# A change to a kernel

A Trainium2 kernel in raw Bass. Each change is traced through the code before it is run; then its result is given, and at the end why.

## The inputs

From the reference program:

~~~python
D_MODEL = 1024
BATCH = 1
SEQ = 512
DEPTH = 1
CHUNK = 64
Q_BLOCK = 128
SB_HEADS = 8
SB_HD = 64
SB_DIM = SB_HEADS * SB_HD
ML_HEADS = 4
ML_HD = 128
ML_DIM = ML_HEADS * ML_HD
CONV_W = 4
MEM_LEN = 256
MEM_HEADS = 4
MEM_HD = 128
MEM_DIM = MEM_HEADS * MEM_HD
N_BRANCH = 3
N_KEYS = 128
N_EXPERTS = N_KEYS * N_KEYS
PEER_HEADS = 8
PEER_QDIM = 256
PEER_HALF = PEER_QDIM // 2
PEER_TOPK = 16
PEER_BLOCK = 128
EPS = 1e-6
IN_COLS = 3 * SB_DIM + 3 * ML_DIM + 2 * ML_HEADS + ML_DIM + MEM_DIM + N_BRANCH * D_MODEL
kernel_name = "hybrid_stickbreak_mlstm_memxattn_peer"
_drawn_inputs = setup_inputs
def setup_inputs(seed: int = 0) -> dict:
    key = jax.random.key(seed)
    ks = jax.random.split(key, 26)
    def nrm(k, shape, scale):
        return jax.random.normal(k, shape, jnp.float32) * scale
    L = DEPTH
    return {
        "x": nrm(ks[0], (BATCH, SEQ, D_MODEL), 1.0),
        "mem": nrm(ks[1], (BATCH, MEM_LEN, D_MODEL), 1.0),
        "g_mix": 1.0 + nrm(ks[2], (L, D_MODEL), 0.1),
        "w_in": nrm(ks[3], (L, D_MODEL, IN_COLS), D_MODEL ** -0.5),
        "b_igate": nrm(ks[4], (L, ML_HEADS), 0.1),
        "b_fgate": 3.0 + nrm(ks[5], (L, ML_HEADS), 0.5),
        "conv_w": nrm(ks[6], (L, CONV_W, 2 * ML_DIM), 0.5),
        "conv_b": nrm(ks[7], (L, 2 * ML_DIM), 0.02),
        "ml_norm_g": 1.0 + nrm(ks[8], (L, ML_HD), 0.1),
        "mem_norm_g": 1.0 + nrm(ks[9], (L, D_MODEL), 0.1),
        "w_mem_kv": nrm(ks[10], (L, D_MODEL, 2 * MEM_DIM), D_MODEL ** -0.5),
        "q_norm_g": 1.0 + nrm(ks[11], (L, MEM_HD), 0.1),
        "k_norm_g": 1.0 + nrm(ks[12], (L, MEM_HD), 0.1),
        "w_sb_o": nrm(ks[13], (L, SB_DIM, D_MODEL), SB_DIM ** -0.5),
        "w_ml_o": nrm(ks[14], (L, ML_DIM, D_MODEL), ML_DIM ** -0.5),
        "w_mem_o": nrm(ks[15], (L, MEM_DIM, D_MODEL), MEM_DIM ** -0.5),
        "b_gate": nrm(ks[16], (L, N_BRANCH * D_MODEL), 0.1),
        "w_out": nrm(ks[17], (L, D_MODEL, D_MODEL), D_MODEL ** -0.5),
        "g_ffn": 1.0 + nrm(ks[18], (L, D_MODEL), 0.1),
        "w_peer_q": nrm(ks[19], (L, D_MODEL, PEER_HEADS * PEER_QDIM), D_MODEL ** -0.5),
        "peer_k1": nrm(ks[20], (L, PEER_HEADS, N_KEYS, PEER_HALF), PEER_HALF ** -0.5),
        "peer_k2": nrm(ks[21], (L, PEER_HEADS, N_KEYS, PEER_HALF), PEER_HALF ** -0.5),
        "peer_u": nrm(ks[22], (L, N_EXPERTS, D_MODEL), D_MODEL ** -0.5),
        "peer_v": nrm(ks[23], (L, N_EXPERTS, D_MODEL), 0.5),
    }
def setup_inputs(seed=0):
    import zlib
    import numpy as np
    out = dict(_drawn_inputs(seed))
    spreads = {}
    factors = {'b_igate': 64.0, 'conv_b': 3.348, 'q_norm_g': 3.16, 'k_norm_g': 3.259}
    for name, (base, spread) in spreads.items():
        noise = np.random.default_rng([zlib.crc32(name.encode()), seed]).standard_normal(out[name].shape)
        drawn = base * np.exp(spread * noise) if base else spread * noise
        out[name] = __import__('jax').numpy.asarray(drawn.astype(out[name].dtype))
    for name, factor in factors.items():
        out[name] = (out[name] * factor).astype(out[name].dtype)
    return out
~~~

## The kernel

This version passes the check below. Parts that the changes do not touch are left out, as marked.

~~~python
from contextlib import ExitStack
import concourse.bass as bass
import numpy as np
from concourse import mybir
F32 = mybir.dt.float32
F32R = mybir.dt.float32r
BF16 = mybir.dt.bfloat16
U32 = mybir.dt.uint32
ALU = mybir.AluOpType
ACT = mybir.ActivationFunctionType
AX = mybir.AxisListType
P = 128
T = 512
TT = T // P
D = 1024
KD = D // P
# ... lines 17 to 21 left out
HD = 128
BANK = 512
# ... lines 24 to 38 left out
RING, N_PRE = 0, NKEYS
# ... lines 40 to 44 left out
SPREAD = 128.0
KEEP = 1.0 - 1.0 / SPREAD
I_T, I_IF, I_N, I_KV, I_G, I_BR, I_OUT, I_PQ = 4, 20, 21, 37, 41, 65, 77, 85
# ... lines 48 to 54 left out
DVE_LOW = (0, 1, I_IF + 1) + tuple(I_KV + d for d in (1, 3, 5, 7)) + (I_PQ - 1,)
# ... lines 56 to 78 left out
C_MIX, C_MEM, C_FFN, C_BGATE, C_CONVW, C_CONVB, C_MLG, C_QG, C_KG, NCOLS = 0, 8, 16, 24, 48, 80, 88, 89, 90, 91
def at_least(eng, sem, value):
    if isinstance(value, int) and value <= 0:
        return
    eng.wait_ge(sem, value)
def build(nc, A, out, gates_dram, pre_dram, acts_dram):
    ctx = ExitStack()
    with ctx:
        def sb(name, cols, dt=F32, rows=P):
            return ctx.enter_context(nc.sbuf_tensor(name, [rows, cols], dt))
        def sem(name):
            return ctx.enter_context(nc.semaphore(name))
        ident = sb("ident", P)
        neg_tri = sb("neg_tri", P)
        neg_ones = sb("neg_ones", P)
        iota_top = sb("iota_top", TOPK)
# ... lines 95 to 100 stand in the diff
        rstd = sb("rstd", 64)
        key_cols = sb("key_cols", 32)
        den = sb("den", 32)
        STORE = 52240
        place = {}
        def carve(name, at, size, dt=F32):
            assert at + size <= STORE, (name, at + size)
            with ExitStack() as held:
                if at:
                    held.enter_context(nc.sbuf_tensor("before_" + name, [P, at], F32))
                place[name] = held.enter_context(nc.sbuf_tensor(name, [P, size], dt))
            return place[name][:, :]
# ... lines 113 to 155 left out
        gate_s = carve("gate_s", 45072, 4096)
        merged_r = carve_r("merged_r", 30720, 8192)
        h_res = carve("h_res", 0, 4096)
# ... lines 159 to 166 stand in the diff
        act_stage = carve("act_stage", 34816, 2048)
        qryT = carve("qryT", 26624, 2048)
        keysT = carve("keysT", 28672, 2048)
# ... lines 170 to 186 left out
        xs3 = xs.rearrange("p (t d) -> p t d", d=D)
        mems3 = mems.rearrange("p (t d) -> p t d", d=D)
# ... lines 189 to 191 left out
        mr4 = parts(memT_r, KD, MEM)
        gr4 = parts(merged_r, KD, T)
        hr4 = parts(hT_r, KD, T)
# ... lines 195 to 200 stand in the diff
        wx4 = w_x.rearrange("p (s w c) -> p s w c", s=2, w=2)
        projT3 = projT.rearrange("p (g t) -> p g t", t=T)
        projR3 = projT_r.rearrange("p (g t) -> p g t", t=T)
# ... lines 204 to 231 left out
        S_X, S_Q, S_K, S_ML, S_H = 0, 6, 22, 30, 46
# ... lines 233 to 250 left out
        vr = vraw.rearrange("p (s c) -> p s c", c=D)
# ... lines 252 to 265 left out
        def bank(b, n=1):
            return ps[:, b * BANK:(b + n) * BANK]
        def block_bank(k):
            return bank(k + 1 if k < KD - 2 else k - 5)
# ... lines 270 to 278 left out
        def slot_of(n):
            if isinstance(n, int) and 2 <= n < 4:
                return wy4[:, n - 2]
            return wx4[:, n - I_PQ] if isinstance(n, int) and I_PQ <= n < I_PQ + 2 else wr4[:, n % 2]
# ... lines 283 to 285 left out
        row_out, row_in, if_in = sem("row_out"), sem("row_in"), sem("if_in")
# ... lines 287 to 300 left out
        h_scaled_act, h_factors = sem("h_scaled_act"), sem("h_factors")
        proj_out, n_out, pq_out, h_out, out_tile = sem("proj_out"), sem("n_out"), sem("pq_out"), sem("h_out"), sem("out_tile")
# ... lines 303 to 305 left out
        y_hi, y_lo, m_hi, m_lo = sem("y_hi"), sem("y_lo"), sem("m_hi"), sem("m_lo")
# ... lines 307 to 320 left out
        qkT_done, qkT_out = sem("qkT_done"), sem("qkT_out")
        ms_ready, mmax_ready, mexp_ready, mp_ready, mpT_done, mpT_out, my_done, my_out = (
            sem("ms_ready"), sem("mmax_ready"), sem("mexp_ready"), sem("mp_ready"), sem("mpT_done"),
# ... lines 324 to 329 stand in the diff
        oh_ready, e2_ready, gate_done, gate_out = sem("oh_ready"), sem("e2_ready"), sem("gate_done"), sem("gate_out")
        block_stored = [sem(f"block_stored{s}") for s in range(2)]
        act_stored = [sem(f"act_stored{s}") for s in range(4)]
# ... lines 333 to 348 left out
        def wait_low_u(eng, n):
            if isinstance(n, int) and n < N_TOP:
                at_least(eng, u_lo, n + 1)
# ... lines 352 to 355 left out
        def _(pool):
# ... lines 357 to 359 left out
            pool.memset(eps_col[:, :], EPS).then_inc(const_set, 1)
# ... lines 361 to 377 left out
            def low_ws(base, count):
                def four(o, m):
                    for q in range(m):
# ... lines 381 to 383 left out
                        pool.tensor_tensor(wr4[:, n % 2, 1, :], raw3[:, n % 4, :], wr4[:, n % 2, 0, :].bitcast(F32),
                                           ALU.subtract).then_inc(w_lo_ready, 1)
# ... lines 386 to 390 left out
            def low_one(n):
                pool.tensor_tensor(slot_of(n)[:, 1, :], raw3[:, n % 4, :], slot_of(n)[:, 0, :].bitcast(F32),
                                   ALU.subtract).then_inc(w_lo_ready, 1)
            for side in range(2):
                for k in range(KD):
                    n = side * KD + k
                    pool.wait_ge(xT_hi, n + 1)
                    pool.tensor_scalar(x_scaled[:, n, :], side_of(xr4[:, 0], k, side).bitcast(F32), SPREAD - 1.0, 1.0,
                                       ALU.mult, ALU.mult).then_inc(x_far, 1)
            for n in range(2, 6):
                pool.wait_ge(w_hi_ready, n)
                at_least(pool, item_done, n - 3)
# ... lines 403 to 406 left out
                low_ws(n, 1)
            low_ws(I_G + GATES_IN_KV, 14)
            for h in range(MLH):
# ... lines 410 to 417 stand in the diff
                s_ = slot_of(n)
                pool.tensor_tensor(s_[:, 1, :], raw3[:, n % 4, :], s_[:, 0, :].bitcast(F32),
                                   ALU.subtract).then_inc(w_lo_ready, 1)
            low_ws(I_PQ + 4, ITEMS - I_PQ - 4)
# ... lines 422 to 424 left out
            for n in range(N_TOP):
                pool.wait_ge(u_hi, n + 1)
                pool.tensor_tensor(u2[n % 4][:, 1, :], u_raw[n % 4], u2[n % 4][:, 0, :].bitcast(F32),
                                   ALU.subtract).then_inc(u_lo, 1)
        @block.sync
        def _(sp):
# ... lines 431 to 437 left out
            sp.dma_start(cols[:, :], A["cols"]).then_inc(params_in, 16)
# ... lines 439 to 450 left out
            load_item(4, 0)
            load_item(5, 1)
            sp.wait_ge(rstd_made, 1)
# ... lines 454 to 461 stand in the diff
                for s in range(4):
                    load_item(i * 4 + s, s, 1 - I_T, 3)
            sp.wait_ge(rows_made, 1)
            sp.dma_start(acts_dram[0, 0:4, :], r_max).then_inc(row_out, 16)
            loaded = I_KV - 1
            for m in range(24):
                while loaded <= gate_at(m) + 4:
# ... lines 469 to 475 stand in the diff
                    sp.wait_ge(s_ready, MLH)
                    sp.dma_start(xa3, A["x"].rearrange("(t p) d -> p t d", p=P)).then_inc(xa_in, 16)
                sp.wait_ge(pre_out, m + 1)
# ... lines 479 to 483 left out
            def load_pre(p):
                at_least(sp, br_used if p < 8 else gated, 2 * p - (6 if p < 8 else 14))
                sp.dma_start(gate_s3[:, p % 4, :], pre_dram[p]).then_inc(pre_back[p % 4], 16)
            for p in range(4):
                load_pre(p)
# ... lines 489 to 496 stand in the diff
                        load_item(i * 4 + (I_OUT + s), (I_OUT + s) % 4, 1, made_by_dve)
            load_items(I_OUT, I_PQ, MIX_LOW)
            for n in range(I_PQ, I_PQ + 4):
                load_item(n, n % 4)
            sp.wait_ge(h_out, 2 * TT)
            sp.dma_start(keysT3, A["keysT"]).then_inc(keys_in, 16)
            load_items(I_PQ + 4, ITEMS, len(DVE_LOW))
# ... lines 504 to 507 left out
            def load_v(n, s):
                at_least(sp, v_lo, n - 3)
# ... lines 510 to 514 left out
            def load_g(c, s):
                at_least(sp, w_full, (c - 1) * CH)
                for b in range(0, NBLK, NBLK // 2):
                    part_of_g(c, s, b)
            def load_act(n, s):
                at_least(sp, w_full, n - 3)
                sp.dma_start(ai3[:, s, :], acts_dram[n]).then_inc(act_back[s], 16)
# ... lines 522 to 527 left out
            def spill(n, s):
                sp.wait_ge(gelu_done, n + 1)
                sp.dma_start(acts_dram[n], as3[:, s, :]).then_inc(act_stored[s], 16)
# ... lines 531 to 581 left out
            for t in range(TT - 1):
                sp.wait_ge(flushed, t + 1)
                sp.dma_start(out[t * P:(t + 1) * P, :], h3[:, t, :]).then_inc(stored, 16)
            for h in range(2):
                c_ = slice(h * BANK, (h + 1) * BANK)
                sp.wait_ge(flushed, TT + h)
                sp.dma_start(out[(TT - 1) * P:TT * P, c_], h3[:, TT - 1, c_]).then_inc(stored, 16)
            sp.wait_ge(stored, 16 * (TT + 1))
        @block.tensor
        def _(pe):
# ... lines 592 to 750 left out
            def half(h):
# ... lines 752 to 851 left out
            for h in range(NH):
# ... lines 853 to 866 left out
                at_least(pe, my_out, h)
# ... lines 868 to 871 left out
            def branch(b):
                pe.wait_ge(y_hi, b + 1)
                for i in range(4):
# ... lines 875 to 879 left out
                    for w in range(2):
                        if w:
                            take_item(b * 4 + n, MIX_LOW)
                            if i == 0:
                                pe.wait_ge(y_lo, b + 1)
# ... lines 885 to 896 left out
            for b in range(2):
                pe.wait_ge(m_lo, 2 + 2 * b)
                for j in range(4):
                    n = I_OUT + 4 * b + j
                    if n < I_PQ - 2:
                        n_item(n, n % 2, j, 4 * b, gr4, TT, made=(m_hi, m_lo) if b == 0 else (None, None))
            def out_part(j, t, high_done=None):
                n = I_OUT + 4 + j
                for w in range(2):
                    for k in range(2):
                        ins = pe.matmul(bank(4 + t), gr4[:, w, 2 * j + k, t * P:(t + 1) * P],
                                        wr4[:, n % 2, w, k * BANK:(k + 1) * BANK],
# ... lines 909 to 912 left out
            take_item(I_PQ - 2)
            out_part(2, 0)
            out_part(2, 1)
            take_item(I_PQ - 1)
# ... lines 917 to 921 left out
            out_part(3, 3, hi_used).then_inc(item_done, 1)
            def turn_block(t, k):
                ins = turn(block_bank(k)[:, t * P:(t + 1) * P], hs3[:, t, k * P:(k + 1) * P])
# ... lines 925 to 940 stand in the diff
                pe.wait_ge(pq_out, g + 1)
                at_least(pe, score_out, g - 1)
                for t in range(TT):
# ... lines 944 to 947 left out
            def query_part(n, w, k):
                return pe.matmul(bank(query_bank(n)), wx4[:, n, w, k * P:(k + 1) * P], hr4[:, w, k, :],
                                 start=k + w == 0, stop=k == KD - 1 and w == 1, skip_group_check=True)
            high_ready(I_PQ + 1)
            for k in range(KD):
                if 2 <= k < 4:
                    pe.wait_ge(hT_out, k - 1)
                    for t in range(TT):
                        turn_block(t, KD - 4 + k)
                pe.wait_ge(hT_hi, k + 1)
# ... lines 958 to 961 left out
                if k == 2:
                    take_item(I_PQ)
                if k >= 2:
                    pe.wait_ge(hT_out, k - 1)
                    query_part(0, 1, k - 2)
            pe.wait_ge(hT_out, KD)
            query_part(0, 1, KD - 2)
            query_part(0, 1, KD - 1).then_inc(item_done, 1)
            take_item(I_PQ + 1)
# ... lines 971 to 973 left out
            for n in range(1, 4):
                if n > 1:
                    t_item(I_PQ + n, I_PQ + n, query_bank(n), hr4)
# ... lines 977 to 980 left out
            for n in range(4, 16):
                pe.wait_ge(pq_out, n - 3)
                t_item(I_PQ + n, I_PQ + n, query_bank(n), hr4)
# ... lines 984 to 986 left out
            def turn_lists(t):
                pe.wait_ge(list_ready, t + 1)
                at_least(pe, list_out, t)
# ... lines 990 to 992 left out
            def up(n, s, first=0, last=16):
                for i in range(first, last):
                    k, w = i // 2, i % 2
                    if i == 0:
                        wait_low_u(pe, n)
                        at_least(pe, gelu_done, n - 1)
# ... lines 999 to 1017 left out
            pe.wait_ge(hT_out, KD)
# ... lines 1019 to 1070 left out
        def _(act):
            steps = [0]
            def link(ins):
                steps[0] += 1
                ins.then_inc(act_step, 1)
                act.wait_ge(act_step, steps[0])
# ... lines 1077 to 1079 left out
            for dst, src in ((tri_r, neg_tri[:, :]), (ones_r, neg_ones[:, :]), (ident_bf, ident[:, :]), (mask_bf, mask)):
                act.activation(dst, src, ACT.Copy).then_inc(sb_consts, 1)
# ... lines 1082 to 1087 left out
            def high_w(n, q, back=2):
# ... lines 1089 to 1092 left out
                act.activation(slot_of(n)[:, 0, :], raw3[:, q, :], ACT.Copy, scale=KEEP).then_inc(w_hi_ready, 1)
            def high_x(k, side):
                act.wait_ge(turned, side * KD + k // 2 * 2 + 2)
                act.activation(side_of(xr4[:, 0], k, side), x_part(k, side), ACT.Copy,
                               scale=cols[:, C_MIX + k:C_MIX + k + 1]).then_inc(xT_hi, 1)
# ... lines 1098 to 1101 left out
            act.activation(wr4[:, 1, 0, :], raw3[:, 1, :], ACT.Copy, scale=KEEP).then_inc(w_one_hi, 1)
# ... lines 1103 to 1109 left out
            act.activation(roots[:, 0:TT], sums[:, 0:TT], ACT.Sqrt, bias=eps_col[:, :],
                           scale=1.0 / D).then_inc(rooted, 1)
            high_w(3, 3, back=4)
            def mem_high(k):
                act.wait_ge(turned, 2 * KD + k + 2)
                for i in (k, k + 1):
                    act.activation(mr4[:, 0, i, :], mem_part(i), ACT.Copy,
                                   scale=cols[:, C_MEM + i:C_MEM + i + 1]).then_inc(memT_hi, 1)
                for i in (k, k + 1):
                    act.wait_ge(memT_hi, i + 1)
                    act.activation(mem_scaled[:, i, :], mr4[:, 0, i, :].bitcast(F32), ACT.Copy,
                                   scale=SPREAD - 1.0).then_inc(mem_far, 1)
# ... lines 1122 to 1128 left out
            act.activation(roots[:, TT:S_Q], sums[:, TT:S_Q], ACT.Sqrt, bias=eps_col[:, :],
                           scale=1.0 / D).then_inc(rooted, 1)
# ... lines 1131 to 1160 left out
            act.activation(roots[:, S_Q:S_ML], sums[:, S_Q:S_ML], ACT.Sqrt, bias=eps_col[:, :],
                           scale=1.0 / HD).then_inc(qk_rooted, 1)
# ... lines 1163 to 1174 left out
            def hi_part(h):
                act.wait_ge(keep_ready, h + 1)
                act.activation(lkr[0][h % 2], lk[h % 2], ACT.Copy).then_inc(keep_hi, 1)
# ... lines 1178 to 1184 left out
            def split_high(h):
                act.activation(projR3[:, h, :], projT3[:, 8 + h, :], ACT.Copy, scale=1.0 / SPREAD).then_inc(ml_split_hi, 1)
                act.activation(projR3[:, 4 + h, :], projT3[:, 12 + h, :], ACT.Copy, scale=KEEP).then_inc(ml_split_hi, 1)
            act.wait_ge(silu_done, 8)
            act.preload_act_table_set("natural_log_exp_and_others")
            for p in range(PAIRS):
# ... lines 1191 to 1198 left out
                if p == 0:
                    act.wait_ge(rows_made, 1)
                    act.activation(r_m, r_m, ACT.Exp, scale=-1.0).then_inc(thr_made, 1)
                if p < PAIRS - 1:
                    split_high(p)
            for h in range(MLH):
                act.wait_ge(d_ready, h + 1)
                act.activation(ew[h], ew[h], ACT.Exp, scale=-1.0).then_inc(e_ready, 1)
# ... lines 1207 to 1212 left out
            for h in range(NH):
                act.wait_ge(qkT_done, h + 1)
                act.activation(mem_qT3[:, h, :], bank(h), ACT.Copy, scale=qg_scaled[:, 0:1]).then_inc(qkT_out, 1)
            act.wait_ge(qkT_done, NH + 1)
            act.activation(mem_kT, bank(4, 2), ACT.Copy, scale=cols[:, C_KG:C_KG + 1]).then_inc(qkT_out, 1)
            act.wait_ge(ml_squared, 1)
            act.activation(roots[:, S_ML:S_H], sums[:, S_ML:S_H], ACT.Sqrt, bias=eps_col[:, :],
                           scale=1.0 / HD).then_inc(ml_factors, 1)
            act.wait_ge(y_out, PAIRS)
            act.activation(y_r[:, 0:2048], y_sbT, ACT.Copy, scale=1.0 / SPREAD).then_inc(y_hi, 1)
            high_ws(I_G + 23)
            def mem_exp(h):
                act.wait_ge(mmax_ready, h + 1)
                at_least(act, mpT_done, h - 1)
                for t in range(TT):
                    at = (h % 2) * 2 * BANK + t * MEM
# ... lines 1229 to 1235 left out
            for h in range(NH):
                act.wait_ge(mpT_done, h + 1)
                at_least(act, my_done, h - 1)
                act.activation(probsT[:, h % 2, :, :], bank(4, 2).rearrange("p (m t) -> p m t", t=T),
                               ACT.Copy).then_inc(mpT_out, 1)
                if h + 2 < NH:
                    mem_exp(h + 2)
                elif h == 2:
                    for q in range(MLH):
                        act.wait_ge(mlT_done, q + 1)
                        act.activation(yT[1][:, q, :], bank(q), ACT.Copy,
                                       scale=cols[:, C_MLG:C_MLG + 1]).then_inc(mlT_out, 1)
            high_ws(I_G + 25)
            act.wait_ge(mlT_out, MLH)
            act.activation(y_r[:, 4096:6144], y_mlT, ACT.Copy, scale=1.0 / SPREAD).then_inc(y_hi, 1)
            high_w(I_BR + 2, (I_BR + 2) % 4)
            act.wait_ge(my_out, NH)
            act.wait_ge(y_lo, 1)
            act.activation(y_r[:, 8192:10240], y_memT, ACT.Copy, scale=1.0 / SPREAD).then_inc(y_hi, 1)
            def gate_of(p):
                act.wait_ge(pre_back[p % 4], p // 4 * 16 + 16)
                for e in range(2):
                    pre = gate_s3[:, p % 4, e * T:(e + 1) * T]
                    b_ = C_BGATE + 2 * p + e
                    ins = act.activation(pre, pre, ACT.Sigmoid, bias=cols[:, b_:b_ + 1])
                ins.then_inc(sig_done, 1)
            def merged_hi(q):
                act.wait_ge(br_used, 18 + 2 * q)
                act.activation(merged_r[:, q * D:(q + 1) * D], bank(2 * q, 2), ACT.Copy,
                               scale=1.0 / SPREAD).then_inc(m_hi, 1)
# ... lines 1266 to 1275 left out
            merged_hi(3)
            def square_h(b, t):
                c_ = S_H + 4 * (1 - b) + t
# ... lines 1279 to 1284 stand in the diff
                link(square_h(0, t))
            high_ws(I_PQ - 1)
            link(square_h(0, 2))
# ... lines 1288 to 1315 stand in the diff
                act.wait_ge(score_done, g + 1)
                at_least(act, score_used, g + 1 - SCORE_SLOTS)
                act.activation(sc3[:, g % SCORE_SLOTS, :], bank(4 + s % 2), ACT.Copy).then_inc(score_out, 1)
            def high_u(n, s):
                act.wait_ge(u_in[s], (n - s) * 4 + 16 if isinstance(n, int) else n * 4 + (16 - 4 * s))
                at_least(act, u_done, n - 3)
                act.activation(u2[s][:, 0, :], u_raw[s], ACT.Copy, scale=KEEP).then_inc(u_hi, 1)
            def query(n):
                act.wait_ge(item_done, I_PQ + n + 1)
                at_least(act, score_done, n - 3)
                act.activation(qryT3[:, n % 4, :], bank(query_bank(n)), ACT.Copy).then_inc(pq_out, 1)
                if 2 <= n < 14:
                    high_w(I_PQ + n + 2, (I_PQ + n + 2) % 4)
# ... lines 1329 to 1352 left out
            def gate_copy(g, i):
                act.wait_ge(gate_done, g + 1)
                act.activation(stage4[:, i // 4 % 2, :, (i % 4) * GT:(i % 4 + 1) * GT],
                               bank(2 + 2 * (i % 4 % 3), 2).rearrange("p (q k) -> p k q", k=NKEYS),
                               ACT.Copy).then_inc(gate_out, 1)
            def gate_blocks(j):
                for b in range(4):
                    at_least(act, block_stored[b % 2], j * 32 + (b // 2) * 16)
# ... lines 1361 to 1375 left out
            def prepare(n, s):
                act.wait_ge(v_in[s], (n - s) * 4 + 16 if isinstance(n, int) else n * 4 + (16 - 4 * s))
                at_least(act, down_done, n - 3)
                act.activation(v2[s][:, 0, :], vr[:, s, :], ACT.Copy, scale=KEEP).then_inc(v_hi, 1)
                act.wait_ge(w_full, n + 1)
                act.activation(w2[:, s, 0, :], wf[:, s % 2, :], ACT.Copy, scale=1.0 / SPREAD).then_inc(w_hi, 1)
# ... lines 1382 to 1395 left out
        def _(dve):
            steps = [0]
            def link(ins):
                steps[0] += 1
                ins.then_inc(dve_step, 1)
                dve.wait_ge(dve_step, steps[0])
            dve.wait_ge(const_made, 4)
            dve.tensor_tensor(rest_r, neg_ones[:, :], neg_tri[:, :], ALU.subtract).then_inc(sb_consts, 1)
            def low_w(n):
                dve.wait_ge(w_hi_ready, max(n, 1))
                at_least(dve, item_done, n - 1)
                dve.tensor_tensor(wr4[:, n % 2, 1, :], raw3[:, n % 4, :], wr4[:, n % 2, 0, :].bitcast(F32),
# ... lines 1408 to 1413 stand in the diff
                                     op0=ALU.mult, op1=ALU.mult, accum_out=sums[:, 0:1]).then_inc(squared, 1)
            dve.wait_ge(w_in[0], 16)
            dve.tensor_scalar(wr4[:, 0, 0, :], raw3[:, 0, :], KEEP, None, ALU.mult).then_inc(w_hi_ready, 1)
            low_w(0)
            def x_low(k, side):
# ... lines 1419 to 1421 left out
                dve.scalar_tensor_tensor(out=side_of(xr4[:, 1], k, side), in0=x_part(k, side), scalar=key_cols[:, k:k + 1],
                                         in1=x_scaled[:, n, :], op0=ALU.mult, op1=ALU.subtract).then_inc(xT_out, 1)
            def mem_low(k):
                dve.wait_ge(mem_far, k + 1)
                dve.scalar_tensor_tensor(out=mr4[:, 1, k, :], in0=mem_part(k), scalar=key_cols[:, KD + k:KD + k + 1],
                                         in1=mem_scaled[:, k, :], op0=ALU.mult, op1=ALU.subtract).then_inc(memT_out, 1)
# ... lines 1428 to 1430 left out
            dve.tensor_tensor(wr4[:, 1, 1, :], raw3[:, 1, :], wr4[:, 1, 0, :].bitcast(F32), ALU.subtract).then_inc(w_lo_dve, 1)
# ... lines 1432 to 1434 left out
            dve.reciprocal(rstd[:, 0:TT], roots[:, 0:TT]).then_inc(rstd_made, 1)
            for k in range(4):
                mem_low(k)
            def take_keys():
                dve.wait_ge(rooted, 2)
                link(dve.reciprocal(rstd[:, TT:S_Q], roots[:, TT:S_Q]))
                dve.wait_ge(item_done, K_AT[3] + 1)
                for t in range(MT):
                    dve.tensor_scalar(mem_k3[:, t, :], bank(6 + t), rstd[:, TT + t:TT + t + 1], None,
                                      ALU.mult).then_inc(k_out, 1)
            def square_keys():
                dve.wait_ge(k_out, MT)
                link(dve.tensor_tensor(qk_squares[:, 2048:3072], mem_k, mem_k, ALU.mult))
                dve.tensor_reduce(sums[:, S_K:S_ML], qk_squares[:, 2048:3072].rearrange("p (g c) -> p g c", c=HD), AX.X,
                                  ALU.add).then_inc(qk_squared, 1)
            dve.wait_ge(row_in, 16)
            link(dve.tensor_copy(rstd_b.rearrange("q (t p) -> q t p", p=P), rstd_p.rearrange("q (p t) -> q t p", p=P)))
            def conv(g):
                dve.wait_ge(proj_out, g + 1)
                at_least(dve, silu_done, g - 1)
                x_, y_ = projT3[:, 8 + g, :], conv_out[:, g % 2, :]
                w = [cols[:, C_CONVW + g * 4 + k:C_CONVW + g * 4 + k + 1] for k in range(4)]
                link(dve.tensor_scalar(y_, x_, w[3], cols[:, C_CONVB + g:C_CONVB + g + 1], ALU.mult, ALU.add))
                for k in range(3):
                    lag = 3 - k
                    ins = dve.scalar_tensor_tensor(out=y_[:, lag:T], in0=x_[:, 0:T - lag], scalar=w[k],
                                                   in1=y_[:, lag:T], op0=ALU.mult, op1=ALU.add)
# ... lines 1462 to 1493 left out
            dve.tensor_tensor(r_m, r_b, r_max, ALU.add).then_inc(rows_made, 1)
# ... lines 1495 to 1515 left out
            for m in range(3):
                take_gate(m)
                low_w(I_KV + 3 + 2 * m)
                if m == 0:
                    dve.wait_ge(n_out, 4 * TT)
                    link(dve.tensor_tensor(qk_squares[:, 0:2048], mem_q, mem_q, ALU.mult))
                    dve.tensor_reduce(sums[:, S_Q:S_K], qk_squares[:, 0:2048].rearrange("p (g c) -> p g c", c=HD), AX.X,
                                      ALU.add).then_inc(qk_squared, 1)
# ... lines 1524 to 1530 left out
            def norm_q():
# ... lines 1532 to 1534 left out
                dve.tensor_tensor(q_, q_, spread(rstd[:, S_Q:S_K], 16, HD), ALU.mult).then_inc(qk_normed, 1)
            def norm_k():
                k_ = mem_k.rearrange("p (g c) -> p g c", c=HD)
                dve.tensor_tensor(k_, k_, spread(rstd[:, S_K:S_ML], 8, HD), ALU.mult).then_inc(qk_normed, 1)
# ... lines 1539 to 1555 left out
            def low_part(h):
                dve.wait_ge(keep_hi, h + 1)
                dve.tensor_tensor(lkr[1][h % 2], lk[h % 2], lkr[0][h % 2].bitcast(F32), ALU.subtract).then_inc(keep_lo, 1)
            def take_y(p):
                dve.wait_ge(y_done, p + 1)
                dve.tensor_scalar(yT[0][:, p, :], bank(6), SPREAD, None, ALU.mult).then_inc(y_out, 1)
            def decay(h):
                if h == 0:
                    dve.wait_ge(row_in, 32)
# ... lines 1565 to 1571 left out
            def split_low(h):
                dve.wait_ge(ml_split_hi, 2 * h + 1)
                dve.scalar_tensor_tensor(out=projR3[:, 8 + h, :], in0=projR3[:, h, :].bitcast(F32), scalar=1.0 - SPREAD,
                                         in1=projT3[:, 8 + h, :], op0=ALU.mult, op1=ALU.add).then_inc(ml_split_lo, 1)
                dve.wait_ge(ml_split_hi, 2 * h + 2)
                dve.tensor_tensor(projR3[:, 12 + h, :], projT3[:, 12 + h, :], projR3[:, 4 + h, :].bitcast(F32),
                                  ALU.subtract).then_inc(ml_split_lo, 1)
# ... lines 1579 to 1641 left out
            dve.tensor_reduce(sums[:, S_ML:S_H], squares.rearrange("p (g c) -> p g c", c=HD), AX.X,
                              ALU.add).then_inc(ml_squared, 1)
# ... lines 1644 to 1666 left out
            def low_y(b):
                dve.wait_ge(y_hi, b + 1)
                dve.scalar_tensor_tensor(out=y_r[:, b * 4096 + 2048:(b + 1) * 4096],
                                         in0=y_r[:, b * 4096:b * 4096 + 2048].bitcast(F32), scalar=1.0 - SPREAD,
                                         in1=(y_sbT, y_mlT, y_memT)[b], op0=ALU.mult, op1=ALU.add).then_inc(y_lo, 1)
# ... lines 1672 to 1677 left out
            for h in range(NH):
# ... lines 1679 to 1685 left out
                dve.tensor_scalar(yT[2][:, h, :], bank(6), SPREAD, None, ALU.mult).then_inc(my_out, 1)
                if h + 2 < NH:
                    mem_share(h + 2)
            def gate_branch(b, i):
                dve.wait_ge(item_done, b * 4 + (I_BR + i + 1))
                dve.wait_ge(sig_done, b * 4 + (i + 1))
                for e in range(2):
                    g = 2 * i + e
                    dve.scalar_tensor_tensor(out=mergedT3[:, g, :] if b == 0 else bank(g), in0=bank(g), scalar=SPREAD,
# ... lines 1695 to 1698 left out
                for e in range(2):
# ... lines 1700 to 1702 left out
                    dve.tensor_tensor(m_ if b == 1 else bank(g), bank(g), m_, ALU.add).then_inc(br_used, 1)
            def merged_lo(q):
                dve.wait_ge(m_hi, q + 1)
                dve.scalar_tensor_tensor(out=merged_r[:, 4096 + q * D:4096 + (q + 1) * D],
                                         in0=merged_r[:, q * D:(q + 1) * D].bitcast(F32), scalar=1.0 - SPREAD,
                                         in1=bank(2 * q, 2), op0=ALU.mult, op1=ALU.add).then_inc(m_lo, 1)
            low_y(1)
            dve.wait_ge(y_lo, 2)
# ... lines 1711 to 1714 left out
                gate_branch(1, i)
            for i in (0, 2):
                gate_branch(2, i)
# ... lines 1718 to 1751 stand in the diff
            def add_last(t):
                if t < TT - 1:
                    dve.wait_ge(out_tile, t + 1)
# ... lines 1755 to 1777 stand in the diff
                    return x[:, g * width:(g + 1) * width]
                for g in range(n):
                    ins = dve.max(vals[g][:, 0:8], at(src, g))
# ... lines 1781 to 1796 left out
            def candidates(t):
# ... lines 1798 to 1800 left out
                link(dve.tensor_tensor(cand[:, t % 2 * 2048:(t % 2 + 1) * 2048].rearrange(
                    "p (h i j) -> p h i j", i=TOPK, j=TOPK),
                                       v_[:, :, 0, :].unsqueeze(3).broadcast_to([P, PH, TOPK, TOPK]),
                                       v_[:, :, 1, :].unsqueeze(2).broadcast_to([P, PH, TOPK, TOPK]), ALU.add))
# ... lines 1805 to 1810 left out
            def winners(t):
                L = lists[t % 2]
                b_ = best_v.rearrange("p (h r) -> p h r", r=TOPK)
                dve.tensor_tensor(L.gate.rearrange("p (h r) -> p h r", r=TOPK), b_,
                                  b_[:, :, 0:1].broadcast_to([P, PH, TOPK]), ALU.subtract).then_inc(cand_top, 1)
# ... lines 1816 to 1823 left out
            def finish_lists(t):
# ... lines 1825 to 1830 left out
                for n in range(2):
                    dve.tensor_reduce(L.out[:, n, :], pick[n].rearrange("p (q i) -> p q i", i=TOPK), AX.X, ALU.add)
# ... lines 1833 to 1838 left out
            def take_lists(t):
                c_ = slice(t * P, (t + 1) * P)
# ... lines 1841 to 1843 left out
                dve.tensor_tensor(e_bf[:, 3, c_], bank(2)[:, 2 * P:3 * P], e_bf[:, 2, c_],
                                  ALU.subtract).then_inc(list_out, 1)
# ... lines 1846 to 1873 left out
            def low_u(n, s):
                dve.wait_ge(u_hi, n + 1)
                dve.tensor_tensor(u2[s][:, 1, :], u_raw[s], u2[s][:, 0, :].bitcast(F32),
                                  ALU.subtract).then_inc(u_lo_dve, 1)
# ... lines 1878 to 1895 left out
            def prepare_four(c, par, first=0, last=CH):
                for s in range(first, last):
# ... lines 1898 to 1906 left out
                    dve.tensor_tensor(v2[s][:, 1, :], vr[:, s, :], v2[s][:, 0, :].bitcast(F32),
                                      ALU.subtract).then_inc(v_lo, 1)
                    dve.wait_ge(w_hi, n + 1)
                    dve.scalar_tensor_tensor(out=w2[:, s, 1, :], in0=w2[:, s, 0, :].bitcast(F32),
                                             scalar=-KEEP * SPREAD, in1=wf[:, s % 2, :], op0=ALU.mult,
                                             op1=ALU.add).then_inc(w_lo, 1)
# ... lines 1913 to 1923 left out
            for q in range(TT - 1):
                dve.wait_ge(tile_done, q + 1)
                dve.scalar_tensor_tensor(out=h3[:, q, :], in0=bank(2 * q, 2), scalar=SPREAD, in1=h3[:, q, :],
                                         op0=ALU.mult, op1=ALU.add).then_inc(flushed, 1)
            for h in range(2):
                c_ = slice(h * BANK, (h + 1) * BANK)
                dve.wait_ge(tile_done, TT + h)
                dve.scalar_tensor_tensor(out=h3[:, TT - 1, c_], in0=bank(2 * TT - 2 + h), scalar=SPREAD,
                                         in1=h3[:, TT - 1, c_], op0=ALU.mult, op1=ALU.add).then_inc(flushed, 1)
def layouts(I):
    def f(n):
        return np.asarray(I[n])
    def cols(v):
# ... lines 1937 to 1968 left out
def kernel(**inputs):
# ... lines 1970 to 1978 left out
    acts_dram = nc.dram_tensor("acts_out", (N_PRE - RING, P, T), F32, kind="Internal").ap()
# ... lines 1980 to 1982 left out
~~~

## The check

Each version is built for the chip and then run in the instruction-level simulator with its race detector on. The run must end, and the outputs must be finite and agree with the reference within bounds. A version can fail by a data race, a semaphore race, a deadlock, NaN or inf, wrong values, a read of memory that it has not written, or a refusal by the build. The simulator fills memory that was never written with NaN and refuses most reads of bytes that still belong to an earlier tile.

## Change 1, to the kernel above

~~~diff
--- before.py
+++ after.py
@@ -95,6 +95,7 @@
         eps_col = sb("eps_col", 1)
         cols = sb("cols", NCOLS)
         qg_scaled = sb("qg_scaled", 1)
+        g_small = sb("g_small", KD)
         bif = sb("bif", 2, rows=4)
         sums = sb("sums", 64)
         roots = sb("roots", 64)
@@ -159,8 +160,7 @@
         hT_r = carve_r("hT_r", 4096, 8192)
         h_scaled = carve("h_scaled", 22528, 4096)
         junk = carve("junk", 43008, 1024)
-        g_row = carve("g_row", 44032, 1024)
-        g_line = carve("g_line", 45072, 1024)
+        h_far = carve("h_far", 44032, 2048)
         w_x = carve_r("w_x", 46096, 4096)
         u_raw = [carve(f"uraw{s}", at, 1024) for s, at in enumerate((12288, 13312, 22528, 23552))]
         u_pairs = [carve_r(f"u_r{s}", at, 2048) for s, at in enumerate((24576, 36864, 18432, 20480))]
@@ -195,6 +195,7 @@
         h3 = h_res.rearrange("p (t d) -> p t d", d=D)
         hs3 = h_scaled.rearrange("p (t d) -> p t d", d=D)
         xa3 = x_again.rearrange("p (t d) -> p t d", d=D)
+        hf3 = h_far.rearrange("p (k t) -> p k t", t=T)
         raw3 = w_raw.rearrange("p (s c) -> p s c", c=D)
         wr4 = w_r.rearrange("p (s w c) -> p s w c", s=2, w=2)
         wy4 = w_y.rearrange("p (s w c) -> p s w c", s=2, w=2)
@@ -324,6 +325,7 @@
             sem("mpT_out"), sem("my_done"), sem("my_out"))
         h_rooted, h_normed, hT_done, hT_hi, hT_out = (
             sem("h_rooted"), sem("h_normed"), sem("hT_done"), sem("hT_hi"), sem("hT_out"))
+        h_far_made = sem("h_far_made")
         score_done, score_out, score_used = sem("score_done"), sem("score_out"), sem("score_used")
         cand_top, cand_exp, list_ready, list_turned, list_out = (
             sem("cand_top"), sem("cand_exp"), sem("list_ready"), sem("list_turned"), sem("list_out"))
@@ -410,8 +412,13 @@
                 pool.wait_ge(e_ready, h + 1)
                 keep_causal(ew[h], e_masked)
             low_ws(I_G + 18, I_PQ - 1 - I_G - 18)
-            pool.wait_ge(h_normed, TT)
             for n in range(I_PQ, I_PQ + 4):
+                if n == I_PQ + 2:
+                    for k in range(KD):
+                        pool.wait_ge(hT_hi, k + 1)
+                        at_least(pool, hT_out, k - 3)
+                        pool.tensor_scalar(hf3[:, k % 4, :], hr4[:, 0, k, :].bitcast(F32), SPREAD - 1.0, 1.0,
+                                           ALU.mult, ALU.mult).then_inc(h_far_made, 1)
                 pool.wait_ge(w_hi_ready, n)
                 if n >= I_PQ + 2:
                     pool.wait_ge(item_done, n - 3)
@@ -454,8 +461,6 @@
             sp.dma_start(acts_dram[1, 0, :].rearrange("(p t) -> p t", p=P), rstd[:, 0:TT]).then_inc(row_out, 16)
             sp.wait_ge(row_out, 16)
             sp.dma_start(rstd_p, acts_dram[1, 0, :].partition_broadcast(P)).then_inc(row_in, 16)
-            sp.dma_start(acts_dram[2, 0:2, :].rearrange("a b -> (a b)").rearrange("(p k) -> p k", k=KD),
-                         cols[:, C_FFN:C_FFN + KD]).then_inc(row_out, 16)
             for n in range(6, I_IF + 8):
                 load_item(n, n % 4)
             with sp.Fori((I_IF + 8) // 4, (I_KV - 1) // 4) as i:
@@ -469,7 +474,7 @@
                     load_item(loaded, loaded % 4)
                     loaded += 1
                 if m == 1:
-                    sp.wait_ge(row_out, 48)
+                    sp.wait_ge(row_out, 32)
                     sp.dma_start(r_all, acts_dram[0, 0:4, :].rearrange("h t -> (h t)").partition_broadcast(P)
                                  ).then_inc(row_in, 16)
                 if m == 20:
@@ -489,8 +494,6 @@
             for p in range(4, 12):
                 load_item(I_BR + p, (I_BR + p) % 4)
                 load_pre(p)
-            sp.wait_ge(y_lo, 3)
-            sp.dma_start(g_row, acts_dram[2, 0:2, :].rearrange("a b -> (a b)").partition_broadcast(P)).then_inc(row_in, 16)
             def load_items(first, last, made_by_dve):
                 with sp.Fori((first - I_OUT) // 4, (last - I_OUT) // 4) as i:
                     for s in range(4):
@@ -925,16 +928,15 @@
                 if t == TT - 1:
                     ins.then_inc(hT_done, 1)
             def turn_h(t, half):
-                pe.wait_ge(h_normed if t % 2 else h_scaled_act, t // 2 * 2 + half + 1)
+                if t == TT - 1 and half == 1:
+                    pe.wait_ge(h_scaled_act, 1)
+                else:
+                    pe.wait_ge(h_normed, 2 * t + half + 1)
                 for k in range(4 * half, min(4 * half + 4, KD - 2)):
                     if t == 0 and k >= 3:
                         pe.wait_ge(h_out, TT + k - 2)
                     turn_block(t, k)
-            turn_h(0, 0)
-            turn_h(1, 0)
-            turn_h(0, 1)
-            turn_h(1, 1)
-            for t in range(2, TT):
+            for t in range(TT):
                 turn_h(t, 0)
                 turn_h(t, 1)
             def key_scores(g, s):
@@ -1279,6 +1281,7 @@
                 act.wait_ge(h_out, b * TT + t + 1)
                 return act.activation(junk[:, 0:BANK], h3[:, t, b * BANK:(b + 1) * BANK], ACT.Square,
                                       accum_out=sums[:, c_:c_ + 1])
+            link(act.activation(roots[:, 60:61], eps_col[:, :], ACT.Sqrt))
             for n in range(I_OUT + 3, I_OUT + 7):
                 high_w(n, n % 4)
             for t in range(2):
@@ -1288,28 +1291,20 @@
             square_h(0, 3).then_inc(h_rooted, 1)
             for n in range(I_PQ, I_PQ + 2):
                 high_w(n, n % 4, back=n + 4 - I_PQ)
-            link(act.activation(roots[:, 60:61], eps_col[:, :], ACT.Sqrt))
             act.wait_ge(h_factors, 1)
             def root_h(t):
                 c_ = slice(S_H + t, S_H + t + 1)
                 link(square_h(1, t))
                 act.activation(roots[:, c_], sums[:, c_], ACT.Sqrt, bias=sums[:, S_H + 8 + t:S_H + 9 + t],
                                scale=1.0 / (D * SPREAD * SPREAD)).then_inc(h_rooted, 1)
-            def scale_h(t):
-                act.wait_ge(h_factors, t + 2)
-                for b in range(2):
-                    half = slice(b * BANK, (b + 1) * BANK)
-                    act.activation(hs3[:, t, half], hs3[:, t, half], ACT.Copy,
-                                   scale=rstd[:, S_H + t:S_H + t + 1]).then_inc(h_scaled_act, 1)
-            root_h(0)
-            root_h(1)
-            scale_h(0)
-            root_h(2)
-            root_h(3)
-            scale_h(2)
+            for t in range(TT):
+                root_h(t)
+            act.wait_ge(h_factors, TT + 1)
+            act.activation(hs3[:, TT - 1, BANK:D], h3[:, TT - 1, BANK:D], ACT.Copy,
+                           scale=rstd[:, S_H + TT - 1:S_H + TT]).then_inc(h_scaled_act, 1)
             for k in range(KD):
                 act.wait_ge(hT_done, k + 1)
-                act.activation(hr4[:, 0, k, :], block_bank(k), ACT.Copy, scale=1.0 / SPREAD).then_inc(hT_hi, 1)
+                act.activation(hr4[:, 0, k, :], block_bank(k), ACT.Copy, scale=g_small[:, k:k + 1]).then_inc(hT_hi, 1)
             for n in range(I_PQ + 2, I_PQ + 4):
                 high_w(n, n % 4, back=4)
             def score_copy(g, s):
@@ -1408,6 +1403,7 @@
                                   ALU.subtract).then_inc(w_lo_dve, 1)
             dve.wait_ge(params_in, 16)
             dve.tensor_scalar(qg_scaled[:, :], cols[:, C_QG:C_QG + 1], HD_SCALE, None, ALU.mult)
+            dve.tensor_scalar(g_small[:, :], cols[:, C_FFN:C_FFN + KD], 1.0 / SPREAD, None, ALU.mult)
             link(dve.tensor_scalar(key_cols[:, 0:2 * KD], cols[:, C_MIX:C_MIX + 2 * KD], SPREAD, None, ALU.mult))
             dve.wait_ge(x_in[0], 16)
             dve.scalar_tensor_tensor(out=sb_v[:, 0:D], in0=xs3[:, 0, :], scalar=1.0, in1=xs3[:, 0, :],
@@ -1718,34 +1714,23 @@
                 gate_branch(2, i + 1)
                 merged_lo(i)
                 merged_lo(i + 1)
-            dve.wait_ge(row_in, 48)
-            dve.tensor_copy(g_line.rearrange("q (k p) -> q k p", p=P), g_row.rearrange("q (p k) -> q k p", k=KD))
             dve.wait_ge(xa_in, 16)
             def add_x(b, t):
                 c_ = slice(b * BANK, (b + 1) * BANK)
                 dve.tensor_tensor(h3[:, t, c_], bank(4 * b + t), xa3[:, t, c_], ALU.add).then_inc(h_out, 1)
-            def times_g(b, t):
-                c_ = slice(b * BANK, (b + 1) * BANK)
-                dve.wait_ge(h_out, b * TT + t + 1)
-                dve.tensor_tensor(hs3[:, t, c_], h3[:, t, c_], g_line[:, c_], ALU.mult)
             def factor_h(t):
                 c_ = slice(S_H + t, S_H + t + 1)
                 dve.wait_ge(h_rooted, t + 2)
                 dve.reciprocal(rstd[:, c_], roots[:, c_]).then_inc(h_factors, 1)
-            def norm_h(t):
+            def norm_h(t, b):
+                half = slice(b * BANK, (b + 1) * BANK)
                 dve.wait_ge(h_factors, t + 2)
-                for b in range(2):
-                    half = slice(b * BANK, (b + 1) * BANK)
-                    dve.tensor_scalar(hs3[:, t, half], hs3[:, t, half], rstd[:, S_H + t:S_H + t + 1], None,
-                                      ALU.mult).then_inc(h_normed, 1)
+                dve.tensor_scalar(hs3[:, t, half], h3[:, t, half], rstd[:, S_H + t:S_H + t + 1], None,
+                                  ALU.mult).then_inc(h_normed, 1)
             dve.wait_ge(item_done, I_OUT + 4)
             for t in range(TT):
                 add_x(0, t)
-            for t in range(2):
-                times_g(0, t)
             low_w(I_PQ - 1)
-            for t in range(2, TT):
-                times_g(0, t)
             dve.wait_ge(h_rooted, 1)
             dve.tensor_scalar(sums[:, S_H + 8:S_H + 12], sums[:, S_H + 4:S_H + 8], 1.0 / (D * SPREAD * SPREAD),
                               EPS / (SPREAD * SPREAD), ALU.mult, ALU.add).then_inc(h_factors, 1)
@@ -1755,23 +1740,25 @@
                 else:
                     dve.wait_ge(item_done, I_OUT + 8)
                 add_x(1, t)
-            for t in range(2):
-                add_last(t)
-                times_g(1, t)
+            add_last(0)
+            add_last(1)
             factor_h(0)
+            norm_h(0, 0)
+            norm_h(0, 1)
+            add_last(2)
             factor_h(1)
-            add_last(2)
-            norm_h(1)
+            norm_h(1, 0)
             add_last(3)
-            times_g(1, 2)
+            norm_h(1, 1)
             factor_h(2)
-            times_g(1, 3)
+            norm_h(2, 0)
             factor_h(3)
-            norm_h(3)
+            norm_h(2, 1)
+            norm_h(3, 0)
             for k in range(KD):
-                dve.wait_ge(hT_hi, k + 1)
-                dve.scalar_tensor_tensor(out=hr4[:, 1, k, :], in0=hr4[:, 0, k, :].bitcast(F32), scalar=1.0 - SPREAD,
-                                         in1=block_bank(k), op0=ALU.mult, op1=ALU.add).then_inc(hT_out, 1)
+                dve.wait_ge(h_far_made, k + 1)
+                dve.scalar_tensor_tensor(out=hr4[:, 1, k, :], in0=block_bank(k), scalar=cols[:, C_FFN + k:C_FFN + k + 1],
+                                         in1=hf3[:, k % 4, :], op0=ALU.mult, op1=ALU.subtract).then_inc(hT_out, 1)
             def top16(vals, idx, width, src, src2):
                 n = len(vals)
                 def at(x, g):
~~~

### Trace

1. The diff, in its order.
- New SBUF tensor `g_small`, 8 columns.
- `g_row` and `g_line` go; `h_far` is carved at 44032, size 2048, viewed as `hf3` with 4 slots of 512.
- New semaphore `h_far_made`.
- Pool drops its wait on `h_normed`, and before item I_PQ+2 forms eight `hf3` blocks.
- SP drops the `C_FFN` store and the `g_row` load; `row_out` 48 becomes 32; a wait on `y_lo` goes.
- PE changes the `turn_h` waits and order.
- ACT moves the dummy Sqrt earlier, replaces `scale_h` by one half tile, and scales the high part by `g_small`.
- DVE writes `g_small`, drops `times_g`, normalises straight from `h3`, reorders, and forms the low part from `hf3`.

2. Space. `STORE` is 52240 × 4 = 208960 bytes. The printed small tensors are 3 × 512 for `ident`, `neg_tri` and `neg_ones`, 64 for `iota_top`, 4, 364, 4, 8, 3 × 256, and 128 + 128: 3004 bytes. With 32 for `g_small` the total is 211996. The Trainium skill (SBUF) gives about 208 KiB usable, so about 800 bytes remain. Rounding small tensors up to 32 bytes adds about 100. Other `sb` calls may stand in omitted lines; growth is 32 bytes. One semaphore is added; the full count cannot be formed.

3. Does `h_far` overlap something live? It covers 44032..46080. `junk` ends at 44032 and `w_x` starts at 46096. `gate_s` covers 45072..49168, so its slot 0 overlaps. Its last readers are DVE's `gate_branch` calls, ahead of every `add_x` in DVE order. Pool's first write waits `hT_hi` 1; ACT gets there after `square_h(1, 3)` waited `h_out` 8. Closed. Later users of the region in the query phase need `item_done` of I_PQ, which PE raises after `hT_out` 8, hence after the last `hf3` read. Placements in omitted lines cannot be checked further.

4. Row semaphores. `row_out` gets 16 from the `rstd` store and 16 from the `r_max` store, so `row_out` 32 at m == 1 is exact. `row_in` gets 16 from `rstd_p` and 16 from `r_all`; DVE waits 16 and then 32 in `decay`. The wait for 48 went with the load that fed it. The dropped `y_lo` wait stood before the `g_row` DMA; the following `load_item` calls write `w_raw` under their own arguments.

5. What did Pool's `h_normed` wait also protect? The next writes are the low halves of `w_x`: 47120..48144 and 49168..50192. The first lies in `gate_s`. Pool still does `pool.wait_ge(w_hi_ready, n)`, and ACT's `high_w(I_PQ)` follows `square_h(0, 3)`, which waited `h_out` 4. DVE's gate reads are over by then. `x_again` is 4096 wide and live until `h_out` 8; ACT's high halves at 46096 and 48144 are written while it is live, and 49168 + 4096 exceeds `STORE`, so it cannot cover these low halves. The removed wait is not missed.

6. `g_small`. DVE writes it after `params_in`, unlinked, but the linked `key_cols` operation follows on the same queue. ACT reads it after `h_factors` 5, far later in DVE's stream. Its value is g/128 for feature k·128 + partition, the indexing the old `(p k)` to `(k p)` reshuffle produced. A `[P, 1]` scale is legal for ACTIVATE (Trainium skill, ScalarE).

7. ACT's square phase. The Sqrt reading `eps_col` writes `roots` column 60; the used columns are 46..49. `square_h(0, 3)` makes `h_rooted` 1; DVE then makes `h_factors` 1. `root_h(0..3)` wait `h_out` 5..8 and raise `h_rooted` to 2..5. `junk` reuse is linked or crosses the `h_factors` 1 handshake.

8. DVE order by hand. `add_last(0)`, `add_last(1)`: `h_out` 5, 6. `factor_h(0)` waits `h_rooted` 2, needing `h_out` 5: available. `norm_h(0, 0)` waits `h_factors` 2. Does it read `h3` that DVE itself wrote with no semaphore? `h_rooted` 2 required ACT to see `h_out` 5, the completion of `add_x(1, 0)` and earlier adds, so the read is fenced. For t = 2, `h_rooted` 4 needed `h_out` 7; for t = 3, `h_rooted` 5 needed 8, and `add_last(3)` precedes `factor_h(2)`. `out_tile` and the last `item_done` come from PE work issued before any `turn_h`. No cycle.

9. PE. The `norm_h` sequence is (0,0), (0,1), (1,0), (1,1), (2,0), (2,1), (3,0), totals 1..7. `turn_h(t, half)` waits 2t + half + 1: 1, 2, ..., 7 for (3,0), exact. The half (3,1) waits `h_scaled_act` 1. ACT makes it after `h_factors` 1 + 4 = 5, when `rstd` for t = 3 is ready, and `h_out` 8 was already seen. No other engine writes that half. Blocks k = 6, 7 for every t come later in PE order, after all these waits.

10. PSUM banks. `turn_h(0, 0)` uses banks 1..4; banks 1..3 were read by `add_x(0, 1..3)`, complete before `h_normed` 1. Bank 4 waits `h_out` 5, bank 5 waits 6, bank 6 waits 7. Could the wait for 7 hang PE? `add_last(2)` depends on `out_tile` 3, already issued. Blocks 6 and 7 reuse banks 1 and 2 after `hT_out` 1 and 2. ACT's read of each bank ends at `hT_hi` k+1, Pool waits for it, and DVE waits `h_far_made` k+1, so ACT and DVE never read one bank together.

11. `hf3` ring. k = 0..3 wait only `hT_hi` 1..4. k = 4 waits `hT_out` 1, the read of slot 0 done; k = 7 waits `hT_out` 4, slot 3 done. DVE's k needs `h_far_made` k+1, whose Pool operation needs at most `hT_out` k-3. No cycle in the ring.

12. Does Pool's place in its queue block PE? PE needs the low parts of I_PQ at k == 2 and I_PQ+1 afterwards; Pool makes both before the far loop, with ACT's highs issued before `root_h`. ACT makes the highs of I_PQ+2 and I_PQ+3 after eight `hT_hi`, and Pool reaches those items after its loop; PE needs them only after item I_PQ+1.

13. Values. Old high was (g·h)/128, old low X − 127·high. New high is `bank` × g/128; `hf3` is 127·high; new low is `bank` × g − `hf3`. The same decomposition holds, g now being applied after the transpose. The sums of squares use ungained `h3`, as before. Operands are legal: Pool touches SBUF only, and DVE has one PSUM tensor input.

14. Weighing. Nothing printed produces a fault. The riskiest new access is Pool's write of `hf3` over old `gate_s` bytes and its four-slot reuse, closed by `pool.wait_ge(hT_hi, k + 1)` and `at_least(pool, hT_out, k - 3)`. Residual doubt lies in unprinted placements and small-tensor space. The forecast is a pass.

Verdict before the run: it passes the check (chance of passing: 88 in 100).

### Result

The version passed the check. It also gave the right result on a Trainium2 chip.

## Why change 1 passed

A near version deadlocked:

~~~text
DeadlockException: Deadlock detected!
simulate(): machine quiescent with 31 timeline(s) still parked — deadlock:
  core 0 I-11352: parked on SemWait { wait: SyncWait { sync_type: semaphore, id: 131, ant_name: Some("w_lo_ready"), wait_mode: sem_ge_reg, wait_value: None, wait_reg: Some("SP_tmp_820") }, receive_overhead_ns: 0 }
  core 0 I-285: parked on SemWait { wait: SyncWait { sync_type: semaphore, id: 130, ant_name: Some("w_hi_ready"), wait_mode: sem_ge_imm, wait_value: Some(87), wait_reg: None }, receive_overhead_ns: 8 }
[cut]
~~~

From that version to this one:

~~~diff
--- before.py
+++ after.py
@@ -414,5 +414,4 @@
             low_ws(I_G + 18, I_PQ - 1 - I_G - 18)
             for n in range(I_PQ, I_PQ + 4):
-                pool.wait_ge(w_hi_ready, n)
                 if n == I_PQ + 2:
                     for k in range(KD):
@@ -421,4 +420,5 @@
                         pool.tensor_scalar(hf3[:, k % 4, :], hr4[:, 0, k, :].bitcast(F32), SPREAD - 1.0, 1.0,
                                            ALU.mult, ALU.mult).then_inc(h_far_made, 1)
+                pool.wait_ge(w_hi_ready, n)
                 if n >= I_PQ + 2:
                     pool.wait_ge(item_done, n - 3)
~~~

The tightest place is where Pool forms the `hf3` blocks relative to its wait for the item `I_PQ + 2` = 87. In the passing version the far loop stands before `pool.wait_ge(w_hi_ready, n)`. Pool then needs only `hT_hi` k+1 and `hT_out` k-3, and both advance.

The near version waited first. Its message shows a wait on `w_hi_ready` for 87, which fits Pool at n = 87 (likely I-285; the message does not name the engine). ACT makes that high part in `for n in range(I_PQ + 2, I_PQ + 4)`, after its loop of eight `hT_done` waits. `hT_done` 7 needs PE to turn block 6, which stands behind `pe.wait_ge(hT_out, k - 1)`, value 1 at k == 2. `hT_out` 1 needs DVE past `h_far_made` 1, and Pool had not issued that operation. The cycle is Pool, ACT, PE, DVE, Pool. SP's wait on `w_lo_ready` (I-11352) is likely a follower, since Pool raises the later low parts.

The deciding rule comes from the code: a queue runs its waits in program order, so a wait may not precede the work that its own increment depends on. Ring reuse is held by `at_least(pool, hT_out, k - 3)`.

The trace in hindsight. The forecast was right. Step 12 decided it: it put ACT's highs of I_PQ+2 and I_PQ+3 after eight `hT_hi` and said "Pool reaches those items after its loop". With step 10 (blocks 6 and 7 wait `hT_out` 1 and 2) and step 11, that closes the real risk, though the four-engine cycle that the other order makes was not written out. Recounted: `h_normed` 1 to 7, `h_factors` 5, 3004 + 32 + 208960 = 211996 bytes, about 800 left. Steps 3 and 5 rested partly on left-out placements of `x_again` and others, and the waits inside `high_w`; the pass settles the build's space and these overlaps for the simulator, and the chip gave the right result.

To carry over. When work is added to an in-order queue inside a loop over items, check whether the wait just before it is raised only after that work's own consumers have advanced, following the chain through every engine back to the queue.
